# A change to a kernel

A Trainium2 kernel in raw Bass. Each change is traced through the code before it is run; then its result is given, and at the end why.

## The inputs

From the reference program:

~~~python
D_MODEL = 1024
BATCH = 1
SEQ = 512
DEPTH = 2
N_MIXERS = 2
N_MLA_LAYERS = (DEPTH + 1) // 2
N_DIFF_LAYERS = DEPTH // 2
MLA_NOPE = 128
MLA_ROPE = 64
MLA_V = 128
MLA_HEADS = D_MODEL // MLA_V
MLA_Q_LORA = 384
MLA_KV_LORA = 256
MLA_ROPE_THETA = 10000.0
DIFF_HEAD_DIM = 64
DIFF_HEADS = D_MODEL // (2 * DIFF_HEAD_DIM)
DIFF_ROT_DIM = DIFF_HEAD_DIM // 4
ROPE_THETA = 500000.0
D_FF = 4 * D_MODEL
Q_BLOCK = 128
DEEPNORM_ALPHA = (2 * DEPTH) ** 0.25
DEEPNORM_BETA = (8 * DEPTH) ** -0.25
LN_EPS = 1e-5
RMS_EPS = 1e-6
CHUNK = 64
FOX_HEADS = 8
FOX_HEAD_DIM = D_MODEL // FOX_HEADS
RET_HEADS = 4
RET_QK_DIM = D_MODEL // RET_HEADS
RET_V_DIM = 2 * D_MODEL // RET_HEADS
D_FF_2 = -(-8 * D_MODEL // (3 * 256)) * 256
ROPE_BASE = 10000.0
EPS = 1e-6
N_FOX_LAYERS = (DEPTH + 1) // 2
N_RET_LAYERS = DEPTH // 2
_drawn_inputs = setup_inputs
def setup_inputs(seed=0):
    out = dict(first_inputs(seed))
    for name, value in second_inputs(seed + 1).items():
        if name != "x":
            out[name + "_2"] = value
    return out
def setup_inputs(seed=0):
    import zlib
    import numpy as np
    out = dict(_drawn_inputs(seed))
    spreads = {}
    factors = {'mla_q_norm': 8.0,
     'mla_kv_norm': 8.0,
     'diff_lambda_q2': 8.0,
     'diff_subln': 5.651,
     'final_norm_2': 23.687,
     'norm_ffn_2': 2.692,
     'norm_mix_2': 2.89}
    for name, (base, spread) in spreads.items():
        noise = np.random.default_rng([zlib.crc32(name.encode()), seed]).standard_normal(out[name].shape)
        drawn = base * np.exp(spread * noise) if base else spread * noise
        out[name] = __import__('jax').numpy.asarray(drawn.astype(out[name].dtype))
    for name, factor in factors.items():
        out[name] = (out[name] * factor).astype(out[name].dtype)
    return out
~~~

## The kernel

This version passes the check below. Parts that the changes do not touch are left out, as marked.

~~~python
import math
from contextlib import ExitStack
import concourse.bass as bass
import numpy as np
from concourse import mybir
F32 = mybir.dt.float32
F32R = mybir.dt.float32r
I32 = mybir.dt.int32
ACT = mybir.ActivationFunctionType
ALU = mybir.AluOpType
AX = mybir.AxisListType.X
P = 128
T = 512
TT = T // P
D = 1024
KC = D // P
PAIRS = 4
NOPE, ROPE, MV = 128, 64, 128
# ... lines 19 to 24 left out
ALPHA = 4 ** 0.25
LN_EPS, RMS_EPS = 1e-5, 1e-6
LAMBDA_INIT = 0.8 - 0.6 * math.exp(-0.3)
MLA_SCALE = (NOPE + ROPE) ** -0.5
DIFF_SCALE = 64 ** -0.5
FOX_SCALE = 128 ** -0.5
RET_SCALE = RDK ** -0.5
# ... lines 32 to 35 left out
ROWS = {}
for _name, _n in (("ln_mix_g", 16), ("ln_mix_b", 16), ("ln_ffn_g", 16), ("ln_ffn_b", 16), ("norm_mix_2", 16),
                  ("norm_ffn_2", 16), ("mla_q_norm", 3), ("mla_kv_norm", 2), ("diff_subln", 1)):
    ROWS[_name] = (sum(n for _, n in ROWS.values()), _n)
NROWS = sum(n for _, n in ROWS.values())
# ... lines 41 to 45 left out
PACKED = {q: P * (q * (q + 1) // 2) for q in range(TT)}
# ... lines 47 to 67 left out
def plan():
# ... lines 69 to 71 left out
    def done(name, *parts):
# ... lines 73 to 157 left out
def after(names, by=1):
    return [UNITS[INDEX[n] + by][0] for n in names]
# ... lines 160 to 172 left out
    def upto(name, n):
        return sem(name), n + COUNTED.get(name, (name, 0))[1]
    m.sem, m.upto = sem, upto
# ... lines 176 to 181 left out
    m.x_tok = tok[:, :].rearrange("p (t d) -> p t d", t=TT)
# ... lines 183 to 191 left out
    m.rows = view(0, P)
# ... lines 193 to 195 left out
    m.tmp = view(7936, 1536, 3)
# ... lines 197 to 201 left out
    m.rb_q = view(9472, 512)
# ... lines 203 to 207 left out
    m.ident, m.causal, m.tri = (m.consts[:, P * n:P * n + P] for n in range(3))
# ... lines 209 to 225 left out
def weight(m, names, width, kc):
    s = slot(names)
    return tuple(w[:, s, 0:width].rearrange("p (k n) -> p k n", k=kc) for w in (m.w_hi, m.w_lo))
def sp_program(m, sp):
# ... lines 230 to 233 left out
    def load(names, parts, i=None):
        if INDEX[names[0]] >= 2:
            sp.wait_ge(*m.upto("w_lo_ready", along(i, [INDEX[n] - 1 for n in names])))
        for dst, src in parts:
            sp.dma_start(dst, src).then_inc(s(f"w_landed{slot(names)}"), 16)
    def cols(w, first, n):
        return w.rearrange("(k p) n -> p k n", p=P)[:, :, bass.ds(first, n)]
    def rows(w, first, n, c0=0, c1=D):
        return w.rearrange("(k p) n -> p k n", p=P)[:, bass.ds(first, n), c0:c1]
    def wide(names, w, firsts, i=None):
        load(names, [(raw(names, 0, 2048, KC), cols(w, along(i, firsts) if i is not None else firsts[0], 256))], i)
# ... lines 245 to 253 stand in the diff
                  (pe_cols[:, :, 128:256], cols(d["mla_w_dq"][0], 0, P))])
    for name, (at, n) in ROWS.items():
        v = d[name]
        v = v.rearrange("l (k p) -> (l k) p", p=P)
        sp.dma_start(m.rows[at:at + n, :], v).then_inc(s("rows_in"), 16)
    sp.dma_start(m.pos.bitcast(I32), d["positions"].broadcast_to([P, T])).then_inc(s("pos_in"), 16)
    wide(["cq"], d["mla_w_dq"][0], [P])
    def mla_pair(p):
        n = [f"mla.p{p}"]
        uq = raw(n, 0, 1152, 3)
        parts = [(uq[:, :, at:at + width], cols(d["mla_w_uq"][0], p * 2 * (NOPE + ROPE) + first, width)) for at, first, width in
                 ((0, 0, NOPE), (NOPE, NOPE + ROPE, NOPE), (2 * NOPE, NOPE, ROPE), (2 * NOPE + ROPE, 2 * NOPE + ROPE, ROPE))]
        load(n, parts + [(raw(n, 1152, 1024, 2), cols(d["mla_w_ukv"][0], p * 512, 512))])
    mla_pair(0)
    for n, x in enumerate(("q1", "k1", "q2", "k2")):
        sp.dma_start(m.lam_in[:, n, :], d[f"diff_lambda_{x}"].broadcast_to([P, 64])).then_inc(s("lam_in"), 16)
    sp.dma_start(m.wf[:, :, 0:8], cols(d["fox_w_in_2"][0], 3 * D, 8)).then_inc(s("wf_in"), 16)
    sp.dma_start(m.wf[:, :, 8:P], cols(d["fox_w_in_2"][0], 3 * D + 8 - P, P - 8)).then_inc(s("wf_in"), 16)
    sp.dma_start(m.b_f[:, :], d["fox_b_f_2"].broadcast_to([P, 8])).then_inc(s("wf_in"), 16)
# ... lines 273 to 308 left out
    def positions_again():
        sp.wait_ge(*m.upto("mla_rope_made", 2))
        sp.dma_start(m.pos.bitcast(I32), d["positions"].broadcast_to([P, T])).then_inc(s("pos_in"), 16)
# ... lines 312 to 317 left out
    sp.wait_ge(*m.upto("diff_acc", 8 * PAIRS))
    sp.dma_start(m.sel[0:8, :, :], d["c_sel"]).then_inc(s("sel_in"), 16)
    with sp.Fori(0, PAIRS - 1) as i:
        ps = range(1, PAIRS)
# ... lines 322 to 326 left out
    sp.wait_ge(*m.upto("fox_wf_lo", 1))
# ... lines 328 to 340 left out
    def ret_out(hs, i=None):
        for half in range(2):
            names = [f"ret.o{half}{h}" for h in hs]
            first = i * 4 if i is not None else 4 * hs[0]
            load(names, [(raw(names, 0, 2048, 4), rows(w_out, first, 4, 512 * half, 512 * half + 512))], i)
    load(["ret.q0"], [(raw(["ret.q0"], 0, 2048, KC), cols(w_in, 0, 256))])
    for name, first in (("k0", D), ("v00", 2 * D)):
        wide([f"ret.{name}"], w_in, [first])
    sp.wait_ge(*m.upto("ret_norm_sums", 1))
    sp.dma_start(m.ret_tables, d["c_ret"]).then_inc(s("ret_tables_in"), 16)
    for name, first in (("v10", 2 * D + 256), ("g00", 4 * D), ("g10", 4 * D + 256)):
# ... lines 352 to 357 left out
    for t in range(TT):
        sp.wait_ge(*m.upto("out_rows", 2 * (t + 1)))
        sp.dma_start(d["out"][0, t * P:(t + 1) * P, :], m.x_tok[:, t, :]).then_inc(s("out_stored"), 16)
    sp.wait_ge(*m.upto("out_stored", 16 * TT))
# ... lines 362 to 377 left out
def pe_weights(m, pe, names, i=None):
    pe.wait_ge(*m.upto("w_lo_ready", along(i, [INDEX[n] + 1 for n in names])))
def pe_features(m, pe, out, w, c0, x, kc, ready=None, done="blocks_done"):
    mm = m.nc.tensor.matmul
    for k in range(kc):
        if ready:
            ready(k)
        hi, lo = w[0][:, k, c0:c0 + P], w[1][:, k, c0:c0 + P]
        mm(out, hi, x[0][:, k, :], start=k == 0, stop=False)
        mm(out, hi, x[1][:, k, :], start=False, stop=False)
        last = mm(out, lo, x[0][:, k, :], start=False, stop=k == kc - 1)
    last.then_inc(m.sem(done), 1)
# ... lines 390 to 395 left out
        last = mm(out, lo, w[0][:, k, c0:c0 + n], start=False, stop=k == kc - 1)
    return last
def pe_first_blocks(m, pe, t, blocks):
    mm = m.nc.tensor.matmul
    for k in range(KC):
        pe.wait_ge(*m.upto(f"{t}_h_hi", k + 1))
        for out, w, c0 in blocks:
            mm(out, w[0][:, k, c0:c0 + P], m.h_hi[:, k, :], start=k == 0, stop=False)
            mm(out, w[1][:, k, c0:c0 + P], m.h_hi[:, k, :], start=False, stop=False)
    for k in range(KC):
        pe.wait_ge(*m.upto(f"{t}_h_lo", k + 1))
        for out, w, c0 in blocks:
            last = mm(out, w[0][:, k, c0:c0 + P], m.h_lo[:, k, :], start=False, stop=k == KC - 1)
            if k == KC - 1:
                last.then_inc(m.sem("blocks_done"), 1)
def pe_sums(m, squares, out):
    for t in range(TT):
        for n, sq in enumerate(squares):
# ... lines 414 to 418 left out
        last = m.nc.tensor.matmul(out[:, t * P:(t + 1) * P], m.ones[:, :], m.diag[:, t, :], start=True, stop=True)
    return last
def h_ready(m, pe, t):
    def ready(k):
        pe.wait_ge(*m.upto(f"{t}_h_hi", k + 1))
        pe.wait_ge(*m.upto(f"{t}_h_lo", k + 1))
    return ready
def pe_start(m, pe):
# ... lines 427 to 448 stand in the diff
        pe_sums(m, [m.sq[:, j, :] for j in range(first, first + count)], b[n][:, 0:TT]).then_inc(s("lat_sums"), 1)
    for n in range(2):
        pe.wait_ge(*m.upto("lat_diag", TT * (n + 1)))
        pe_spread(m, b[n]).then_inc(s("lat_spread"), 1)
def pe_turn(m, pe, t, c):
    s, b, nc = m.sem, m.bank, m.nc
    pe.wait_ge(*m.upto(f"{t}_probs", c(4, 4)))
    for kbs in ((0,), (1, 3), (2,)):
        for kb in kbs:
            bank, at = TURN_AT[kb]
            for q in range(kb, TT):
                src = m.probs[:, PACKED[q] + kb * P:PACKED[q] + kb * P + P]
                last = nc.tensor.transpose(b[bank][:, at + (q - kb) * P:at + (q - kb) * P + P], src, m.ident)
# ... lines 462 to 467 left out
        last = nc.tensor.matmul(out[:, kb * P:T], m.v[:, kb, j * P:(j + 1) * P], m.turned[:, TURNED[kb]:TURNED[kb] + w],
                                start=n == 0, stop=n == 3, skip_group_check=True)
    last.then_inc(s(f"{t}_values"), 1)
def pe_pairs(m, pe, t):
    s, b, mm = m.sem, m.bank, m.nc.tensor.matmul
    u0, u1, o_bank = b[5], b[6], b[7]
    h = (m.h_hi, m.h_lo)
    q_lat, kv_lat = (m.act_hi[:, 2:5, :], m.act_lo[:, 2:5, :]), (m.act_hi[:, 0:2, :], m.act_lo[:, 0:2, :])
    heads_out = (m.act_hi[:, 5:7, :], m.act_lo[:, 5:7, :])
    def step(i, ps, project, attend):
        first = ps[0] == 0
        def left(sem, per, more):
            pe.wait_ge(*m.upto(f"{t}_{sem}", along(i, [per * p + more for p in ps])))
        def left_before(sem, per, more):
            pe.wait_ge(*m.upto(f"{t}_{sem}", along(i, [per * (p - 1) + more for p in ps])))
# ... lines 483 to 485 left out
        def per_head(j, back=1):
            def c(per, more):
                return along(i, [per * (2 * (p - back) + j) + more for p in ps])
            return c
        def unit(x):
            return [f"mla.p{p}" if t == "mla" else f"{t}.{x}{p}" for p in ps]
        def parts(x):
# ... lines 493 to 501 stand in the diff
            pe_weights(m, pe, unit("k"))
            pe_first_blocks(m, pe, t, [(u0[:, :], weight(m, unit("q"), 2048, KC), 0), (u1[:, :], weight(m, unit("k"), 2048, KC), 0)])
        def queries(j):
            if first:
                pass
            elif j == 1:
                left("q_in", 2, 1)
            elif ps[0] == 1:
                left_before("v_in", TT, TT)
            elif ps[0] > 1:
                output_added(5)
            if t == "mla":
                if j == 0:
                    pe_weights(m, pe, unit("q"), i)
                pe_features(m, pe, q_bank[j][:, :], parts("q"), j * NOPE, q_lat, 3)
            else:
                if j == 0:
                    pe_weights(m, pe, unit("q"), i)
                pe_features(m, pe, q_bank[j][:, :], weight(m, unit("q"), 2048, KC), j * P, h, KC)
        def keys(j):
            if first:
                pass
            elif j == 1:
                left("k_in", 2, 1)
            elif ps[0] == 1:
                left_before("v_in", TT, TT)
            elif ps[0] > 1:
                output_added(6)
            if t == "mla":
                pe_features(m, pe, k_bank[j][:, :], parts("k"), j * (NOPE + MV), kv_lat, 2)
            else:
                if j == 0:
# ... lines 534 to 549 stand in the diff
                w = tuple(a.rearrange("p k (j n) -> p k j n", j=2)[:, :, :, NOPE:NOPE + MV] for a in parts("k"))
                for k in range(2):
                    hi, lo = (a[:, k, tile * P:(tile + 1) * P] for a in kv_lat)
                    mm(out, hi, w[0][:, k], start=k == 0, stop=False)
                    mm(out, hi, w[1][:, k], start=False, stop=False)
                    last = mm(out, lo, w[0][:, k], start=False, stop=k == 1)
            else:
                last = pe_tokens(m, pe, out, weight(m, unit("v"), 2048, KC), h, KC, tile)
# ... lines 558 to 567 stand in the diff
                out = b[bank][:, at:at + w]
                if t == "diff":
                    half = slice(64 * n, 64 * n + 64)
                    if (n, bank) == (1, 2):
                        pe.wait_ge(*m.upto("diff_scores", per_head(j, back)(2 * TT, nth)))
                    mm(out, m.q[half, j, tile], m.k[half, j, 0:w], start=True, stop=True).then_inc(s("diff_scores"), 1)
                    continue
                last = mm(out, m.q[:, j, tile], m.k[:, j, 0:w], start=True, stop=t != "mla")
                if t == "mla":
                    half = slice(ROPE * j, ROPE * j + ROPE)
                    last = mm(out, m.q_pe[half, tile], m.k_pe[half, 0:w], start=False, stop=True)
                last.then_inc(s(f"{t}_scores"), 1)
        def attention(j):
            c = per_head(j)
            pe_turn(m, pe, t, c)
            if j == 1:
# ... lines 584 to 589 stand in the diff
            if t == "diff" and attend:
                pe.wait_ge(*m.upto("diff_o_sq", per_head(j)(1, 1)))
                pe_sums(m, [m.tmp[:, 1, :]], o_bank[:, 0:TT]).then_inc(s("diff_sub_sums"), 1)
        def head_spread(j):
            if t == "diff" and attend:
                pe.wait_ge(*m.upto("diff_sub_diag", per_head(j)(TT, TT)))
                pe_spread(m, o_bank).then_inc(s("diff_sub_spread"), 1)
        def output():
            names = [f"{t}.o{p - 1}" for p in ps]
            pe_weights(m, pe, names, i)
            if project:
                left("v_in", TT, TT)
            left_before("o_lo", 2, 2)
            banks = output_banks(t)
            for n in range(KC):
                if n >= len(banks):
                    left_before("acc", KC, n - len(banks) + 1)
                pe_features(m, pe, b[banks[n % len(banks)]][:, :], weight(m, names, 2048, 2), n * P, heads_out, 2)
        gates = pe_fox_gates(m, pe) if t == "fox" and first else [lambda: None] * 5
        if first and t != "mla":
            queries_and_keys()
        elif project:
            queries(0), keys(0)
        if attend:
            attention(0), scores(1)
        if project:
            queries(1), gates[0]()
        head_sums(0)
        if project:
# ... lines 619 to 626 stand in the diff
        if project:
            values(0)
        head_sums(1)
        if project:
            values(1), gates[2](), values(2)
# ... lines 632 to 639 stand in the diff
        pe.wait_ge(*m.upto("lat_lo", 5))
    step(None, [0], True, False)
    step(None, [1], True, True)
    with pe.Fori(0, PAIRS - 2) as i:
        step(i, list(range(2, PAIRS)), True, True)
    step(None, [PAIRS], False, True)
def pe_fox_gates(m, pe):
    s, b, mm, nc = m.sem, m.bank, m.nc.tensor.matmul, m.nc
    def norm_sums_and_logits():
        pe_norm_sums(m, pe, "fox", b[4])
        pe.wait_ge(*m.upto("fox_wf_lo", 1))
        pe_features(m, pe, b[2][:, :], (m.wf_hi, m.wf_lo), 0, (m.h_hi, m.h_lo), KC, done="fox_logits")
# ... lines 652 to 684 left out
        last = m.nc.tensor.matmul(b[1][:, :], m.ones[:, :], m.sq[:, k, :], start=k == 0, stop=k == KC - 1)
# ... lines 686 to 717 left out
def pe_swiglu(m, pe, t):
    s, b = m.sem, m.bank
    h = (m.h_hi, m.h_lo)
    def wide(x, gs, i, j):
        first = x == "g" and gs[0] == 0 and j == 0
        names = [f"{t}.{x}{g}" for g in gs]
        if j == 0:
            pe_weights(m, pe, names, i)
        if gs[0]:
            pe.wait_ge(*m.upto(f"{t}_{x}_in", along(i, [2 * g + j - 1 for g in gs])))
        pe_features(m, pe, b[j + 2 * (x == "u")][:, :], weight(m, names, 2048, KC), j * P, h, KC, h_ready(m, pe, t) if first else None)
# ... lines 729 to 768 left out
def pe_retention(m, pe):
    s, b, mm, nc = m.sem, m.bank, m.nc.tensor.matmul, m.nc
    h = (m.h_hi, m.h_lo)
    def step(i, hs, project, attend):
        first = hs[0] == 0
        def left(sem, per, more):
            pe.wait_ge(*m.upto(f"ret_{sem}", along(i, [per * x + more for x in hs])))
        def left_before(sem, per, more):
            pe.wait_ge(*m.upto(f"ret_{sem}", along(i, [per * (x - 1) + more for x in hs])))
# ... lines 778 to 787 left out
        def tokens(x, half):
            names = [f"ret.{x}{half}{n}" for n in hs]
            pe_weights(m, pe, names, i)
            for t in range(TT):
# ... lines 792 to 802 left out
                pe_tokens(m, pe, b[(0, 1, 6, 7)[t]][:, 0:256], weight(m, names, 2048, KC), h, KC, t).then_inc(s("blocks_done"), 1)
        def scores():
            left_before("k_roped", 1, 1)
            for kb in (0, 1, 3, 2):
                bank, at = TURN_AT[kb]
                if kb == 2 and hs[0] > 1:
                    pe.wait_ge(*m.upto("ret_acc", along(i, [KC * (n - 2) + 5 for n in hs])))
                for j in range(2):
                    last = mm(b[2 + bank][:, at:at + T - kb * P], m.k[:, j, kb * P:(kb + 1) * P], m.q[:, j, kb * P:T],
                              start=j == 0, stop=j == 1)
                last.then_inc(s("ret_scores"), 1)
# ... lines 814 to 889 left out
def act_split(m, act, names, i=None):
    n0, sl = INDEX[names[0]], slot(names)
    width = SLOT if names[0].startswith("mla.p") else 2048
    act.wait_ge(*m.upto(f"w_landed{sl}", along(i, [LANDED[INDEX[n]] for n in names])))
    if n0 >= 2:
        act.wait_ge(*m.upto("blocks_done", along(i, [UNIT_DONE[UNITS[INDEX[n] - 2][0]] for n in names])))
    m.nc.scalar.activation(m.w_hi[:, sl, 0:width], m.w_raw[:, sl, 0:width], ACT.Copy).then_inc(m.sem("w_hi_ready"), 1)
def act_rope(m, act, t, steps):
    s, run = m.sem, m.nc.scalar.activation
# ... lines 899 to 901 left out
    run(m.rope_sin[:, :], m.ang, ACT.Sin, scale=m.rope_cols[:, c + 1:c + 2]).then_inc(s(f"{t}_rope_made"), 1)
    run(m.turns, m.ang, ACT.Abs).then_inc(s(f"{t}_rope_abs"), 1)
    act.wait_ge(*m.upto(f"{t}_rope_abs", 1))
    run(m.rope_cos[:, :], m.turns, ACT.Sin, scale=-1.0, bias=m.eps[:, 2:3]).then_inc(s(f"{t}_rope_made"), 1)
# ... lines 906 to 917 stand in the diff
    act_split(m, act, ["cq"])
    def latent(n, bank, name, part, gain, at):
        act.wait_ge(*m.upto("blocks_done", BLOCK[name, part]))
        if n == 0:
            act.wait_ge(*m.upto("cols_in", 1))
        run(m.act_hi[:, n, :], bank[:, :], ACT.Copy, scale=col(m, gain, at)).then_inc(s("lat_hi"), 1)
        run(m.sq[:, n, :], bank[:, :], ACT.Square).then_inc(s("lat_sq"), 1)
    latent(0, b[0], "kv", 0, "mla_kv_norm", 0)
    latent(1, b[1], "kv", 1, "mla_kv_norm", 1)
    latent(2, b[3], "pe", 1, "mla_q_norm", 0)
    act_split(m, act, ["mla.p0"])
    latent(3, b[4], "cq", 0, "mla_q_norm", 1)
    latent(4, b[5], "cq", 1, "mla_q_norm", 2)
    for n, width in enumerate((KVL, QL)):
# ... lines 932 to 934 left out
    for n, (bank, rows) in enumerate(((b[0], m.rb[:, :]), (b[1], m.rb_q))):
        act.wait_ge(*m.upto("lat_spread", n + 1))
        run(rows, bank[:, :], ACT.Copy).then_inc(s("lat_rows"), 1)
def act_std(m, act, t, bank):
    s, run = m.sem, m.nc.scalar.activation
    act.wait_ge(*m.upto(f"{t}_norm_sums", 1))
    run(m.std[:, 0:TT], bank[:, 0:TT], ACT.Sqrt, scale=1 / D, bias=m.eps[:, 1:2]).then_inc(s(f"{t}_norm_std"), 1)
def act_rows(m, act, t, bank):
    act.wait_ge(*m.upto(f"{t}_norm_spread", 1))
    m.nc.scalar.activation(m.rb[:, :], bank[:, :], ACT.Copy).then_inc(m.sem(f"{t}_norm_in"), 1)
def act_input(m, act, t, done, count, gain, row):
    s, run = m.sem, m.nc.scalar.activation
    for k in range(KC):
        act.wait_ge(*m.upto(done, count + k + 1))
        run(m.h_hi[:, k, :], m.x[:, k, :], ACT.Copy, scale=col(m, gain, KC * row + k)).then_inc(s(f"{t}_h_hi"), 1)
        run(m.sq[:, k, :], m.x[:, k, :], ACT.Square).then_inc(s(f"{t}_sq"), 1)
def act_layernorm(m, act, t, to, shift, row, second):
    s, run = m.sem, m.nc.scalar.activation
# ... lines 953 to 956 left out
    if to == "fox":
        act.wait_ge(*m.upto("wf_in", 48))
        run(m.wf_hi, m.wf[:, :, :], ACT.Copy).then_inc(s("fox_wf_hi"), 1)
    act.wait_ge(*m.upto(f"{t}_sums", 1))
    run(m.rb[:, :], m.bank[1][:, :], ACT.Sqrt, scale=1 / D, bias=m.eps[:, 0:1]).then_inc(s(f"{t}_std"), 1)
    for k in range(KC):
# ... lines 963 to 968 left out
        run(m.h_hi[:, k, :], m.x[:, k, :], ACT.Copy, scale=col(m, "norm_mix_2", k)).then_inc(s("fox_h_hi"), 1)
def act_pairs(m, act, t):
    s, b, run = m.sem, m.bank, m.nc.scalar.activation
    u0, u1, o_bank = b[5], b[6], b[7]
    def step(i, ps, project, attend):
        last = {p: (f"{t}.o{p - 1}" if p else f"{t}.v0" if t != "mla" else "mla.p0") for p in ps}
        def per_head(j, back=1):
# ... lines 976 to 978 left out
        def exps(j, back=1):
            c = per_head(j, back)
            maps = 2 if t == "diff" else 1
            for q, n, bank, at, end in score_tiles(t):
                w = (q + 1) * P
                out = (m.probs, m.probs2)[n][:, PACKED[q]:PACKED[q] + w]
                src = out if t == "fox" else b[bank][:, at:at + w]
# ... lines 986 to 988 left out
        def turned(j):
            for n, w in enumerate((512, 512, 256)):
                act.wait_ge(*m.upto(f"{t}_turned", per_head(j)(3, n + 1)))
                run(m.turned[:, 512 * n:512 * n + w], b[n][:, 0:w], ACT.Copy).then_inc(s(f"{t}_turned_in"), 1)
        def head_out(j):
            act.wait_ge(*m.upto(f"{t}_values", per_head(j)(1, 1)))
            if t == "diff":
                run(m.tmp[:, 0, :], o_bank[:, :], ACT.Copy).then_inc(s("diff_o_raw"), 1)
                run(m.tmp[:, 1, :], o_bank[:, :], ACT.Square).then_inc(s("diff_o_sq"), 1)
            else:
                run(m.act_hi[:, 5 + j, :], o_bank[:, :], ACT.Copy).then_inc(s(f"{t}_o_hi"), 1)
        def head_std(j):
            if t == "diff" and attend:
                act.wait_ge(*m.upto("diff_sub_sums", per_head(j)(1, 1)))
                run(m.std[:, 0:TT], o_bank[:, 0:TT], ACT.Sqrt, scale=1 / 128, bias=m.eps[:, 1:2]).then_inc(s("diff_sub_std"), 1)
        def head_hi(j):
            if t == "diff" and attend:
                act.wait_ge(*m.upto("diff_o_taken", per_head(j)(1, 1)))
# ... lines 1007 to 1022 stand in the diff
            turned(0), head_out(0), exps(1)
        head_std(0)
        if project and t != "mla" and not (t == "fox" and ps[0] == 0):
            split([f"{t}.v{p}" for p in ps])
        head_hi(0)
        if attend:
            turned(1), head_out(1)
        if project and t != "mla" and not (t == "fox" and ps[0] == 0):
            split([f"{t}.o{p - 1}" for p in ps] if attend else [f"{t}.q1"])
        if project:
            values([0, 1])
        head_std(1)
        if project:
            values([2])
        head_hi(1)
        if project:
# ... lines 1039 to 1054 stand in the diff
        step(i, list(range(2, PAIRS)), True, True)
    step(None, [PAIRS], False, True)
def act_fox_gates(m, act, split_v, split_q):
    s, b, run = m.sem, m.bank, m.nc.scalar.activation
# ... lines 1059 to 1061 left out
    run(m.c_rows[0:8, :], b[2][0:8, :], ACT.Copy).then_inc(s("fox_logit_rows"), 1)
# ... lines 1063 to 1067 left out
    run(e, e, ACT.Exp, scale=-1.0).then_inc(s("fox_gate_steps"), 1)
# ... lines 1069 to 1072 left out
    run(m.c_rows[0:8, :], b[0][0:8, :], ACT.Copy, scale=-1.0).then_inc(s("fox_c_rows"), 1)
def act_fox_sums(m, act):
    s = m.sem
    for n in range(8):
        act.wait_ge(*m.upto("fox_c_spread", n + 1))
        m.nc.scalar.activation(m.neg_c[:, n, :], m.bank[4 + 3 * (n % 2)][:, :], ACT.Copy).then_inc(s("fox_neg_c"), 1)
def act_relu_mlp(m, act, t):
    s, b, run = m.sem, m.bank, m.nc.scalar.activation
# ... lines 1081 to 1104 left out
def act_swiglu(m, act, t, last):
    s, b, run = m.sem, m.bank, m.nc.scalar.activation
# ... lines 1107 to 1114 left out
    def up(gs, i=None):
        act_split(m, act, after([f"{t}.u{g}" for g in gs]), i)
        for j in range(2):
            act.wait_ge(*m.upto(f"{t}_prod", along(i, [2 * g + j + 1 for g in gs])))
            run(m.act_hi[:, 2 * (gs[0] % 2) + j, :], m.prod[:, j, :], ACT.Copy).then_inc(s(f"{t}_a_hi"), 1)
# ... lines 1120 to 1130 left out
def act_retention(m, act):
    s, b, run = m.sem, m.bank, m.nc.scalar.activation
    def step(i, hs, project, attend):
        def left_before(sem, per, more):
            act.wait_ge(*m.upto(f"ret_{sem}", along(i, [per * (x - 1) + more for x in hs])))
        def split(names):
            act_split(m, act, names, i)
# ... lines 1138 to 1152 left out
        if attend:
            for c in range(4):
                left_before("turned", 4, c + 1)
                run(m.act_hi[:, c, :], b[2 + c][:, :], ACT.Copy).then_inc(s("ret_o_hi"), 1)
        if project:
            for x in "vg":
                for half in range(2):
# ... lines 1160 to 1164 left out
                    for t in range(TT):
                        act.wait_ge(*m.upto("blocks_done", block_done(i, names, t)))
                        out = (m.rv if x == "v" else m.rg)[:, t, 256 * half:256 * half + 256]
                        run(out, b[(0, 1, 6, 7)[t]][:, 0:256], ACT.Copy if x == "v" else ACT.Silu, scale=m.rcol[:, t:t + 1])\
                            .then_inc(s(f"ret_{x}_in"), 1)
# ... lines 1170 to 1177 left out
def act_end(m, act):
    s, b, run = m.sem, m.bank, m.nc.scalar.activation
# ... lines 1180 to 1183 left out
    run(m.std[:, 0:TT], m.row_sum[:, 0:TT], ACT.Sqrt, scale=1 / D, bias=m.eps[:, 1:2]).then_inc(s("out_std"), 1)
# ... lines 1185 to 1191 left out
    run = m.nc.scalar.activation
# ... lines 1193 to 1209 left out
def dve_rope(m, dve, t, n_in):
# ... lines 1211 to 1213 left out
    def done(ins):
# ... lines 1215 to 1225 left out
        done(v.scalar_tensor_tensor(out=m.ang, in0=m.turns, scalar=-part, in1=m.ang, op0=ALU.mult, op1=ALU.add))
    done(v.tensor_scalar(m.ang, m.ang, -3.1415925, 3.1415925, ALU.max, ALU.min))
def dve_rstd(m, dve, t, count=1, per=1):
# ... lines 1229 to 1231 left out
    for k in range(TT):
        v.tensor_scalar(m.diag[:, k, :], m.ident, m.rcol[:, k:k + 1], None, ALU.mult).then_inc(s(f"{t}_diag"), 1)
def dve_rotate(m, dve, out, src, swapped, turned, sem_steps, before):
    s, v = m.sem, m.nc.vector
    for n in range(4):
        v.tensor_copy(swapped[32 * n:32 * n + 32, :], src[32 * (n ^ 1):32 * (n ^ 1) + 32, :]).then_inc(s(sem_steps), 1)
    v.tensor_tensor(turned, src, m.rope_cos[:, :], ALU.mult).then_inc(s(sem_steps), 1)
    dve.wait_ge(*m.upto(sem_steps, before(4)))
    v.tensor_tensor(swapped, swapped, m.rope_sin[:, :], ALU.mult).then_inc(s(sem_steps), 1)
    dve.wait_ge(*m.upto(sem_steps, before(6)))
    return v.tensor_tensor(out, turned, swapped, ALU.add)
def dve_start(m, dve):
    s, b, v = m.sem, m.bank, m.nc.vector
    v.memset(m.ones[:, :], 1.0).then_inc(s("set_up"), 1)
    v.memset(m.mean_w[:, :], 1.0 / D).then_inc(s("set_up"), 1)
# ... lines 1247 to 1253 stand in the diff
        dve.wait_ge(*m.upto("lat_sq", n + 1))
        v.scalar_tensor_tensor(out=m.act_lo[:, n, :], in0=bank[:, :], scalar=col(m, gain, at), in1=m.act_hi[:, n, :].bitcast(F32),
                               op0=ALU.mult, op1=ALU.subtract).then_inc(s("lat_lo"), 1)
    latent(0, b[0], "mla_kv_norm", 0)
# ... lines 1258 to 1260 left out
    dve_rotate(m, dve, m.k_pe, b[2][:, :], m.tmp[:, 0, :], m.tmp[:, 1, :], "k_pe_steps", lambda n: n).then_inc(s("k_pe_in"), 1)
# ... lines 1262 to 1264 left out
    for n in range(2):
# ... lines 1266 to 1271 left out
        for k in range(TT):
            v.tensor_scalar(m.diag[:, k, :], m.ident, m.rcol[:, at + k:at + k + 1], None, ALU.mult).then_inc(s("lat_diag"), 1)
# ... lines 1274 to 1279 left out
def dve_sum_chunk(m, dve, t, done, count, k):
    s, v = m.sem, m.nc.vector
    dve.wait_ge(*m.upto(done, count + k + 1))
# ... lines 1283 to 1287 left out
def dve_layernorm(m, dve, t, to, gain, shift, row):
# ... lines 1289 to 1299 left out
    for k in range(KC):
        v.scalar_tensor_tensor(out=m.x[:, k, :], in0=m.x[:, k, :], scalar=col(m, gain, KC * row + k), in1=m.rb[:, :],
                               op0=ALU.mult, op1=ALU.mult).then_inc(s(f"{t}_scaled"), 1)
# ... lines 1303 to 1314 left out
def dve_input_low(m, dve, t, gain, row, k):
    s, v = m.sem, m.nc.vector
    dve.wait_ge(*m.upto(f"{t}_h_hi", k + 1))
    v.scalar_tensor_tensor(out=m.h_lo[:, k, :], in0=m.x[:, k, :], scalar=col(m, gain, KC * row + k),
                           in1=m.h_hi[:, k, :].bitcast(F32), op0=ALU.mult, op1=ALU.subtract).then_inc(s(f"{t}_h_lo"), 1)
# ... lines 1320 to 1338 left out
def dve_pairs(m, dve, t, then):
    s, b, v = m.sem, m.bank, m.nc.vector
    u0, u1, o_bank = b[5], b[6], b[7]
    def step(i, ps, project, attend):
        def per_head(j, back=1):
# ... lines 1344 to 1349 left out
        def maxima(j, back=1):
            c = per_head(j, back)
            for nth, (q, n, bank, at, end) in enumerate(score_tiles(t)):
                w = (q + 1) * P
                dve.wait_ge(*m.upto(f"{t}_scores", c(TT * maps, end)))
                if t == "fox":
# ... lines 1356 to 1358 left out
                    src = m.probs[:, PACKED[q]:PACKED[q] + w]
# ... lines 1360 to 1362 left out
                else:
                    src = b[bank][:, at:at + w]
# ... lines 1365 to 1367 left out
                v.tensor_reduce(m.neg_max[:, maps * q + n:maps * q + n + 1], src, AX, ALU.max, negate=True).then_inc(s(f"{t}_neg_max"), 1)
        def normalize(j, back=1, nths=range(TT)):
            c = per_head(j, back)
            for nth in nths:
# ... lines 1372 to 1378 left out
                if t == "diff":
                    second = m.probs2[:, PACKED[q]:PACKED[q] + w]
                    v.tensor_scalar(second, second, rec[:, 1:2], m.lam[:, 5:6], ALU.mult, ALU.mult).then_inc(s("diff_second"), 1)
                    dve.wait_ge(*m.upto("diff_second", c(TT, nth + 1)))
                    v.scalar_tensor_tensor(out=out, in0=out, scalar=rec[:, 0:1], in1=second, op0=ALU.mult, op1=ALU.add).then_inc(s("diff_probs"), 1)
                else:
                    v.tensor_scalar(out, out, rec, None, ALU.mult).then_inc(s(f"{t}_probs"), 1)
        def take(x, j):
# ... lines 1387 to 1391 left out
            if t == "diff":
                n = [2 * p + j for p in ps]
                scale = DIFF_SCALE if x == "q" else 1.0
                swapped, turned = (m.rtmp[:, 2 * (x == "k") + e, :] for e in range(2))
                if ps[0] or j:
                    dve.wait_ge(*m.upto(f"diff_{x}_in", along(i, n)))
                steps = f"diff_{x}_steps"
                v.scalar_tensor_tensor(out=turned, in0=bank[:, :], scalar=scale, in1=m.rope_cos[:, :], op0=ALU.mult, op1=ALU.mult).then_inc(s(steps), 1)
                v.stream_shuffle(swapped, bank[:, :], ROT_SWAP).then_inc(s(steps), 1)
                dve.wait_ge(*m.upto(steps, along(i, [3 * a + 2 for a in n])))
                v.scalar_tensor_tensor(out=swapped, in0=swapped, scalar=scale, in1=m.rope_sin[:, :], op0=ALU.mult, op1=ALU.mult).then_inc(s(steps), 1)
                dve.wait_ge(*m.upto(steps, along(i, [3 * a + 3 for a in n])))
                v.tensor_tensor(out[:, j, :], turned, swapped, ALU.add).then_inc(s(f"diff_{x}_in"), 1)
                return
            rows = m.rb_q if t == "mla" and x == "q" else m.rb[:, :]
            scale = 1.0 if x == "k" else MLA_SCALE if t == "mla" else FOX_SCALE
            v.scalar_tensor_tensor(out=out[:, j, :], in0=bank[:, :], scalar=scale, in1=rows, op0=ALU.mult, op1=ALU.mult)\
                .then_inc(s(f"{t}_{x}_in"), 1)
        def take_rotated():
# ... lines 1411 to 1417 stand in the diff
                       lambda n: along(i, [6 * p + n for p in ps])).then_inc(s("mla_pe_in"), 1)
        def head_low(j):
            dve.wait_ge(*m.upto(f"{t}_o_hi", per_head(j)(1, 1)))
            src = m.tmp[:, 2, :] if t == "diff" else o_bank[:, :]
            v.tensor_tensor(m.act_lo[:, 5 + j, :], src, m.act_hi[:, 5 + j, :].bitcast(F32), ALU.subtract).then_inc(s(f"{t}_o_lo"), 1)
        def head_rstd(j):
            if t == "diff" and attend:
                dve.wait_ge(*m.upto("diff_sub_std", per_head(j)(1, 1)))
                dve_rstd(m, dve, "diff_sub", per_head(j)(1, 1))
        def head_norm(j):
            dve.wait_ge(*m.upto("diff_sub_spread", per_head(j)(1, 1)))
            dve.wait_ge(*m.upto("diff_o_raw", per_head(j)(1, 1)))
            v.scalar_tensor_tensor(out=m.tmp[:, 2, :], in0=m.tmp[:, 0, :], scalar=m.lam[:, 6:7], in1=o_bank[:, :],
                                   op0=ALU.mult, op1=ALU.mult).then_inc(s("diff_o_taken"), 1)
            head_low(j)
        if t == "fox" and ps[0] == 0:
            dve_fox_gates(m, dve, take)
        if t == "mla" and ps[0] == 0:
# ... lines 1436 to 1441 stand in the diff
            maxima(1), normalize(1)
        head_rstd(0)
        if project and not (t == "fox" and ps[0] == 0):
# ... lines 1445 to 1451 stand in the diff
                head_norm(0)
            if t != "diff":
                head_low(1)
        if project and t == "diff":
            take("k", 1)
        head_rstd(1)
        if attend and t == "diff":
# ... lines 1459 to 1461 left out
        if project:
            maxima(0, back=0)
        if project and not attend:
            normalize(0, back=0)
        if attend:
            banks = output_banks(t)
# ... lines 1468 to 1482 left out
def dve_fox_gates(m, dve, take):
# ... lines 1484 to 1486 left out
    for t in range(TT):
        v.scalar_tensor_tensor(out=m.gate_f[:, 0, t, :], in0=b[2][:, 8 * t:8 * t + 8], scalar=m.rcol[:, t:t + 1], in1=m.b_f[:, :],
                               op0=ALU.mult, op1=ALU.add).then_inc(s("fox_z"), 1)
# ... lines 1490 to 1496 left out
    v.tensor_tensor(e, e, rec, ALU.mult).then_inc(s("fox_log1p"), 1)
# ... lines 1498 to 1507 left out
def dve_lambda(m, dve):
# ... lines 1509 to 1515 left out
    v.tensor_scalar(m.lam[:, 6:7], col(m, "diff_subln", 0), 1.0 - LAMBDA_INIT, None, ALU.mult).then_inc(s("lam_steps"), 1)
# ... lines 1517 to 1519 left out
    v.tensor_scalar(m.lam[:, 5:6], m.lam[:, 4:5], LAMBDA_INIT, -1.0, ALU.add, ALU.mult).then_inc(s("lam_steps"), 1)
    dve.wait_ge(*m.upto("lam_steps", 3))
def dve_relu_mlp(m, dve, t, norm, then):
    s, b, v = m.sem, m.bank, m.nc.vector
    def up(gs, i=None):
        for j in range(2):
            dve.wait_ge(*m.upto(f"{t}_relu", along(i, [2 * g + j + 1 for g in gs])))
            v.tensor_tensor(m.square[:, j, :], m.relu[:, j, :], m.relu[:, j, :], ALU.mult).then_inc(s(f"{t}_squared"), 1)
# ... lines 1528 to 1549 left out
def dve_swiglu(m, dve, t, then):
    s, b, v = m.sem, m.bank, m.nc.vector
    def gate(gs, i=None):
# ... lines 1553 to 1555 left out
        for j in range(2):
# ... lines 1557 to 1559 left out
            v.tensor_tensor(m.gate[:, j, :], b[j][:, :], m.rb[:, :], ALU.mult).then_inc(s(f"{t}_g_in"), 1)
    def up(gs, i=None):
        at = 2 * (gs[0] % 2)
        for j in range(2):
            dve.wait_ge(*m.upto("blocks_done", block_done(i, [f"{t}.u{g}" for g in gs], j)))
            v.tensor_tensor(m.up[:, j, :], b[2 + j][:, :], m.rb[:, :], ALU.mult).then_inc(s(f"{t}_u_in"), 1)
# ... lines 1566 to 1587 left out
def dve_retention(m, dve, then):
    s, b, v = m.sem, m.bank, m.nc.vector
    def step(i, hs, project, attend):
        def left_before(sem, per, more):
            dve.wait_ge(*m.upto(f"ret_{sem}", along(i, [per * (x - 1) + more for x in hs])))
        def take(x):
            out, scale = (m.q, 1.0) if x == "q" else (m.k, RET_SCALE)
# ... lines 1595 to 1718 left out
    mla = 10000.0 ** (-np.arange(0, ROPE, 2) / ROPE)
# ... lines 1720 to 1748 left out
~~~

## The check

Each version is built for the chip and then run in the instruction-level simulator with its race detector on. The run must end, and the outputs must be finite and agree with the reference within bounds. A version can fail by a data race, a semaphore race, a deadlock, NaN or inf, wrong values, a read of memory that it has not written, or a refusal by the build. The simulator fills memory that was never written with NaN and refuses most reads of bytes that still belong to an earlier tile. The race detector takes semaphore waits and drains, with what follows from them, as order. Queue order serves between TensorE's matmuls and transposes, except in the row-tile case below; on another engine it does not order a compute instruction's write after an earlier compute instruction's read, whatever the distance. It also counts as data races, when nothing orders them, two engines on one PSUM bank and 32-partition quadrant, reads included; two matmuls from different row tiles of one tiling mode into one bank and quadrant; and two Pool instructions in which different Q7 cores both read or both write the same 16 partitions, the cores being counted from each operand's start partition. A wait on an engine's compute instruction covers its earlier compute instructions. Most reads of SBUF or PSUM bytes last written under another tensor's name are refused, padding included.

## Change 1, to the kernel above

~~~diff
--- before.py
+++ after.py
@@ -245,9 +245,9 @@
     def tall(names, w, firsts, i=None):
         load(names, [(raw(names, 0, 2048, 2), rows(w, along(i, firsts) if i is not None else firsts[0], 2))], i)
     sp.dma_start(m.consts[:, :], d["c_square"]).then_inc(s("consts_in"), 16)
+    wide(["kv"], d["mla_w_dkv"][0], [0])
     for t in range(TT):
         sp.dma_start(m.x_tok[:, t, :], d["x"][0, t * P:(t + 1) * P, :]).then_inc(s("x_in"), 16)
-    wide(["kv"], d["mla_w_dkv"][0], [0])
     pe_cols = m.w_raw[:, slot(["pe"]), 0:2048].rearrange("p (k n) -> p k n", k=KC)
     load(["pe"], [(pe_cols[:, :, 0:64], cols(d["mla_w_dkv"][0], KVL, ROPE)),
                   (pe_cols[:, :, 64:128], cols(d["mla_w_dkv"][0], KVL, ROPE)),
@@ -427,22 +427,22 @@
     s, b, nc = m.sem, m.bank, m.nc
     h = (m.h_hi, m.h_lo)
     pe.wait_ge(*m.upto("consts_in", 16))
-    pe.wait_ge(*m.upto("x_in", 16 * TT))
-    for k in range(KC):
-        for t in range(TT):
+    for t in range(TT):
+        pe.wait_ge(*m.upto("x_in", 16 * (t + 1)))
+        for k in range(KC):
             last = nc.tensor.transpose(b[k][:, t * P:(t + 1) * P], m.x_tok[:, t, k * P:(k + 1) * P], m.ident)
-        last.then_inc(s("x_turned"), 1)
-    ready = h_ready(m, pe, "mla")
-    for n, name in enumerate(("kv", "pe", "cq")):
+            if t == TT - 1:
+                last.then_inc(s("x_turned"), 1)
+    pe_weights(m, pe, ["kv"])
+    pe.wait_ge(*m.upto("x_scaled", 2))
+    pe_first_blocks(m, pe, "mla", [(b[j][:, :], weight(m, ["kv"], 2048, KC), j * P) for j in range(2)])
+    pe.wait_ge(*m.upto("rows_in", 16 * len(ROWS)))
+    pe.wait_ge(*m.upto("x_scaled", KC))
+    nc.tensor.transpose(b[7][:, 0:NROWS], m.rows[0:NROWS, :], m.ident[0:NROWS, 0:NROWS]).then_inc(s("cols_turned"), 1)
+    for n, name in enumerate(("pe", "cq")):
         pe_weights(m, pe, [name])
         for j in range(2):
-            k = 2 * n + j
-            pe.wait_ge(*m.upto("mla_h_lo", k + 1))
-            pe_features(m, pe, b[k][:, :], weight(m, [name], 2048, KC), j * P, h, KC, ready if k == 0 else None)
-            if k == 0:
-                pe.wait_ge(*m.upto("rows_in", 16 * len(ROWS)))
-                pe.wait_ge(*m.upto("mla_h_lo", KC))
-                nc.tensor.transpose(b[7][:, 0:NROWS], m.rows[0:NROWS, :], m.ident[0:NROWS, 0:NROWS]).then_inc(s("cols_turned"), 1)
+            pe_features(m, pe, b[2 + 2 * n + j][:, :], weight(m, [name], 2048, KC), j * P, h, KC)
     pe.wait_ge(*m.upto("set_up", 2))
     for n, (first, count) in enumerate(((0, 2), (2, 3))):
         pe.wait_ge(*m.upto("lat_lo", first + count))
@@ -493,9 +493,9 @@
             sl = slot(unit(x))
             at, n, k = (0, 1152, 3) if x == "q" else (1152, 1024, 2)
             return tuple(w[:, sl, at:at + n].rearrange("p (k n) -> p k n", k=k) for w in (m.w_hi, m.w_lo))
-        q_bank, k_bank, v_bank = (u0, u0), (u1, u1), (u0, u1)
+        q_bank, k_bank, v_bank, rotated_bank = (u0, u0), (u1, u1), (u0, u1), u0
         if first and t == "mla":
-            q_bank, k_bank = (u0, b[4]), (u1, o_bank)
+            q_bank, k_bank, v_bank, rotated_bank = (u0, b[4]), (u1, o_bank), (b[2], b[3]), b[1]
         elif first:
             q_bank, k_bank, v_bank = (u0, b[0]), (u1, b[1]), (o_bank, u1)
         def queries_and_keys():
@@ -534,16 +534,17 @@
                     pe_weights(m, pe, unit("k"), i)
                 pe_features(m, pe, k_bank[j][:, :], weight(m, unit("k"), 2048, KC), j * P, h, KC)
         def rotated_queries():
-            left("q_in", 2, 1 if first else 2)
-            pe_features(m, pe, u0[:, :], parts("q"), 2 * NOPE, q_lat, 3)
+            if first:
+                pe.wait_ge(*m.upto("lat_rows", 2))
+            else:
+                left("q_in", 2, 2)
+            pe_features(m, pe, rotated_bank[:, :], parts("q"), 2 * NOPE, q_lat, 3)
         def values(tile):
             if tile == 0 and t != "mla":
                 pe_weights(m, pe, unit("v"), i)
-            if tile == 0 and t == "mla":
-                left("pe_in", 1, 1)
-            elif tile == 0 and not first:
-                left("q_in", 2, 2)
-            elif tile == 2:
+            if tile == 0 and not first:
+                left("pe_in", 1, 1) if t == "mla" else left("q_in", 2, 2)
+            elif tile == 2 and not (first and t == "mla"):
                 left("k_in", 2, 1 if first else 2)
             out = v_bank[tile // 2][:, 256 * (tile % 2):256 * (tile % 2) + 256]
             if t == "mla":
@@ -558,10 +559,13 @@
             last.then_inc(s("blocks_done"), 1)
         def scores(j, back=1):
             ready = left_before if back else left
-            ready("q_in", 2, 2 if first else j + 1)
-            ready("k_in", 2, 2 if first else j + 1)
+            second = first and t != "mla"
+            ready("q_in", 2, 2 if second else j + 1)
+            ready("k_in", 2, 2 if second else j + 1)
             if t == "mla":
                 ready("pe_in", 1, 1)
+            if t == "mla" and first:
+                left("v_in", TT, TT)
             for nth, (q, n, bank, at, _) in enumerate(score_tiles(t)):
                 w = (q + 1) * P
                 tile = slice(q * P, (q + 1) * P)
@@ -584,6 +588,8 @@
                 pe.wait_ge(*m.upto("diff_o_taken" if t == "diff" else f"{t}_o_lo", c(1, 0)))
             elif ps[0] > 1:
                 output_added(7)
+            else:
+                left_before("k_in", 2, 2)
             left_before("v_in", TT, TT)
             pe_values(m, pe, t, c, j, o_bank)
         def head_sums(j):
@@ -619,8 +625,6 @@
             keys(1), gates[1]()
             if t == "mla":
                 rotated_queries()
-                if first:
-                    scores(0, back=0)
         head_spread(0)
         if attend:
             attention(1)
@@ -632,8 +636,7 @@
         head_spread(1)
         if project:
             values(3), gates[3](), gates[4]()
-            if not (first and t == "mla"):
-                scores(0, back=0)
+            scores(0, back=0)
         if attend:
             output()
     if t == "mla":
@@ -906,12 +909,17 @@
 def act_start(m, act):
     s, b, run = m.sem, m.bank, m.nc.scalar.activation
     act_split(m, act, ["kv"])
+    def residual(k):
+        act.wait_ge(*m.upto("mla_h_lo", k + 1))
+        run(m.x[:, k, :], b[k][:, :], ACT.Copy, scale=ALPHA).then_inc(s("x_scaled"), 1)
     for k in range(KC):
         act.wait_ge(*m.upto("x_turned", k + 1))
         run(m.h_hi[:, k, :], b[k][:, :], ACT.Copy).then_inc(s("mla_h_hi"), 1)
-        run(m.x[:, k, :], b[k][:, :], ACT.Copy, scale=ALPHA).then_inc(s("x_scaled"), 1)
-        if k == 3:
-            act_split(m, act, ["pe"])
+        if k >= 4:
+            residual(k - 4)
+    act_split(m, act, ["pe"])
+    for k in range(4, KC):
+        residual(k)
     act.wait_ge(*m.upto("cols_turned", 1))
     run(m.cols[:, :], b[7][:, 0:NROWS], ACT.Copy).then_inc(s("cols_in"), 1)
     act_rope(m, act, "mla", ROPE_STEPS)
@@ -1007,16 +1015,19 @@
                 run(m.act_hi[:, 5 + j, :], m.tmp[:, 2, :], ACT.Copy).then_inc(s("diff_o_hi"), 1)
         def values(tiles):
             names = [f"mla.p{p}" if t == "mla" else f"{t}.v{p}" for p in ps]
+            banks = (u0, u1) if ps[0] else (b[2], b[3]) if t == "mla" else (o_bank, u1)
             for tile in tiles:
                 part = tile | 1
                 act.wait_ge(*m.upto("blocks_done", block_done(i, names, f"v{part}" if t == "mla" else part)))
-                src = (o_bank if ps[0] == 0 and t != "mla" else u0, u1)[tile // 2][:, 256 * (tile % 2):256 * (tile % 2) + 256]
+                src = banks[tile // 2][:, 256 * (tile % 2):256 * (tile % 2) + 256]
                 scale = 1.0 if t == "diff" else m.rcol[:, tile:tile + 1]
                 run(m.v[:, tile, :], src, ACT.Copy, scale=scale).then_inc(s(f"{t}_v_in"), 1)
         def split(names):
             act_split(m, act, names, i)
         if t == "mla" and attend:
             split([f"mla.o{p - 1}" for p in ps] if project else after(["mla.o3"]))
+        if t == "mla" and project and not attend:
+            split(["mla.p1"])
         if t == "fox" and ps[0] == 0:
             act_fox_gates(m, act, lambda: split(["fox.v0"]), lambda: split(["fox.q1"]))
         if attend:
@@ -1039,16 +1050,15 @@
             values([3])
             if t == "fox" and ps[0] == 0:
                 act_fox_sums(m, act)
+            if t != "mla" and not attend:
+                split([f"{t}.k1"])
             exps(0, back=0)
-            if t == "mla":
+            if t == "mla" and attend:
                 split([f"mla.p{p + 1}" if p < PAIRS - 1 else f"mla.o{p}" for p in ps])
-            else:
+            elif attend:
                 done = [last[p] for p in ps]
-                if attend:
-                    split(after(done, 1))
-                    split(after(done, 2))
-                else:
-                    split([f"{t}.k1"])
+                split(after(done, 1))
+                split(after(done, 2))
     step(None, [0], True, False)
     step(None, [1], True, True)
     with act.Fori(0, PAIRS - 2) as i:
@@ -1247,7 +1257,7 @@
     for n, value in enumerate((LN_EPS, RMS_EPS, math.pi / 2)):
         v.memset(m.eps[:, n:n + 1], value).then_inc(s("set_up"), 1)
     for k in range(KC):
-        dve.wait_ge(*m.upto("x_scaled", k + 1))
+        dve.wait_ge(*m.upto("mla_h_hi", k + 1))
         v.tensor_tensor(m.h_lo[:, k, :], b[k][:, :], m.h_hi[:, k, :].bitcast(F32), ALU.subtract).then_inc(s("mla_h_lo"), 1)
     dve_rope(m, dve, "mla", 1)
     def latent(n, bank, gain, at):
@@ -1411,7 +1421,8 @@
             dve.wait_ge(*m.upto("blocks_done", block_done(i, unit("q"), "pe")))
             if ps[0]:
                 dve.wait_ge(*m.upto("mla_pe_in", along(i, ps)))
-            v.scalar_tensor_tensor(out=m.tmp[:, 2, :], in0=u0[:, :], scalar=MLA_SCALE, in1=m.rb_q, op0=ALU.mult, op1=ALU.mult)\
+            src = u0 if ps[0] else b[1]
+            v.scalar_tensor_tensor(out=m.tmp[:, 2, :], in0=src[:, :], scalar=MLA_SCALE, in1=m.rb_q, op0=ALU.mult, op1=ALU.mult)\
                 .then_inc(s("mla_pe_scaled"), 1)
             dve.wait_ge(*m.upto("mla_pe_scaled", along(i, [p + 1 for p in ps])))
             dve_rotate(m, dve, m.q_pe, m.tmp[:, 2, :], m.tmp[:, 0, :], m.tmp[:, 1, :], "mla_pe_steps",
@@ -1436,6 +1447,8 @@
             dve.wait_ge(*m.upto("lat_rows", 2))
         if project and not (t == "fox" and ps[0] == 0):
             take("q", 0), take("k", 0)
+        if t == "mla" and not attend:
+            take_rotated()
         if attend:
             if t != "diff":
                 head_low(0)
@@ -1445,7 +1458,7 @@
             take("q", 1)
             if t != "diff":
                 take("k", 1)
-        if project and t == "mla":
+        if project and attend and t == "mla":
             take_rotated()
         if attend:
             if t == "diff":
~~~

### Trace

1. The hunks in order.
   - SP: the `kv` load goes ahead of the four `x_in` DMAs.
   - `pe_start`: transposes run t outside, k inside, with `x_in` waited at 16, 32, 48, 64. `kv` uses `pe_first_blocks` into b0/b1 after `x_scaled` 2, then `cols_turned` into b7, then `pe` and `cq` into b2..b5.
   - `pe_pairs`: in MLA step 0, values use b2/b3 and rotated queries use b1.
   - `rotated_queries`, `values`: first-step waits change.
   - `scores`: first MLA waits are q_in 1, k_in 1, pe_in 1, v_in 4.
   - `attention`: step 1 gains `left_before("k_in", 2, 2)` before b7.
   - Schedule: `scores(0, back=0)` always follows `values(3)`.
   - `act_start`: residual copies trail by four and wait on `mla_h_lo`; the `pe` split moves.
   - `act_pairs`: the value source becomes b2/b3, the `mla.p1` split moves to the top of step 0, and the `k1` split goes before the exps.
   - `dve_start` waits on `mla_h_hi`. `take_rotated` reads b1 and runs earlier in step 0.

2. SP order. `wide(["kv"])` has INDEX below 2, so `load` takes no wait. It touches its own w_raw slot and w_landed semaphore. The four x DMAs follow with no wait between them:
   `for t in range(TT): sp.dma_start(m.x_tok[:, t, :], ...).then_inc(s("x_in"), 16)`.
   The kv move is harmless.

3. The x_in waits. The old code waited once for `16 * TT` = 64, the full total. The new code does `pe.wait_ge(*m.upto("x_in", 16 * (t + 1)))`.
   - t=0: the wait is x_in >= 16, and transposes then read `m.x_tok[:, 0, ...]`. Can increments other than DMA 0's meet this wait? All four DMAs share x_in and may be in flight together, because SP never waits between them.
   - The Trainium skill's page on DMA bandwidth and descriptors says a transfer raises its semaphore by up to 16 separate engine increments, and that completion is not FIFO per issuing engine. It also says that with two DMAs in flight on one semaphore, a wait for 16·(k+1) can pass before DMA k has fully landed.
   - Example: DMA 0 has 15 of its engines done and DMA 1 has one done. The sum is 16 and PE proceeds while eight partitions of x_tok tile 0 are not written.
   - t=1: x_in >= 32 has the same problem with DMAs 2 and 3 in flight.
   - t=2: x_in >= 48 can be met with help from DMA 3.
   - t=3: x_in >= 64 is the total and is sound.
   Does something else order the x DMAs? The preceding `consts_in` wait concerns another DMA, and `pe_weights(["kv"])` comes after all transposes. Nothing printed does. Three waits can be met by different increments.

4. Comparison with other multi-DMA semaphores printed: rows_in is waited at `16 * len(ROWS)`, wf_in at 48 for three DMAs, out_stored at `16 * TT`. Each is a total. The second positions load waits for `mla_rope_made` before reusing pos_in. Weight loads wait on w_lo_ready before reusing a slot. None of these is a partial wait on unordered DMAs, so they do not clear step 3.

5. Transposes by bank. At t=3 each k gives one `x_turned` increment, so x_turned k+1 means b[k] is complete. PE then goes on to other banks. ACT reads b[k] for h_hi and DVE reads b[k] after mla_h_hi k+1. ACT's residual k reads b[k] only after mla_h_lo k+1. The engines never meet on one bank.

6. ACT loop. k=0..3 gives h_hi only; k=4 gives h_hi 4 then residual 0; k=7 gives residual 3; then the `pe` split and residuals 4..7. DVE needs only mla_h_hi, so residual 0's wait (h_lo 1) can always be met. No cycle.

7. kv blocks. PE waits x_scaled 2, which implies h_lo 2, so both readers of b0 and b1 are done. `pe_first_blocks` then waits h_hi and h_lo k by k. It raises blocks_done twice, first for block 0 then block 1, so the kv, pe, cq order is unchanged. The `cq` split waits for kv to be done, which PE reaches without it. x_scaled 8 frees b2..b7 before the columns transpose and the pe/cq blocks. This closes.

8. `dve_start` no longer waits x_scaled, yet DVE later adds into m.x. `dve.wait_ge(*m.upto("lat_sq", n + 1))` waits on an ACT instruction after all residuals, and such a wait covers earlier ACT writes. Closed.

9. MLA step 0 banks. q0 is in b5, k0 in b6, q1 in b4, k1 in b7. `lat_lo` 5 frees the latent banks, and its chain through lat_sq covers the b7 columns read. Rotated queries go to b1 after `lat_rows` 2, which is ACT's final read of b1. Values go to b2/b3, where b3's latent read is covered. DVE's k_pe read of b2 stands before left-out lines 1262 to 1264, where its remaining latents presumably sit; lat_lo 5 then covers it.

10. `scores(0, back=0)` waits q_in 1, k_in 1, pe_in 1, v_in 4. pe_in covers DVE's read of b1, and v_in 4 covers ACT's reads of b2/b3. b4 (q1) is not covered by q_in 1. The banks of `score_tiles("mla")` are left out, so whether b4 is among them cannot be settled. Turned tiles use b0..b2 and are written later.

11. DVE step 0: q0, k0, rotated, q1, k1. The rotated take waits for the "pe" block count, which PE reaches without DVE because q1 and k1 have their own banks. tmp was last read by the k_pe rotation; blocks_done chains through PE's lat_lo wait back past it. No cycle and no stale overwrite.

12. Step 1. `attention(0)` writes b7 after k_in 2, which is DVE's read of k1. `queries(0)` waits v_in 4 and writes b5, whose q0 reader was ordered by q_in 1. For fox and diff the extra k_in wait is already satisfied.

13. Splits. `mla.p1` at the top of step 0 waits for the blocks of the unit two earlier, `cq`, already done. The order p1, o0, p2 is kept. For fox and diff, `k1` needs v0's blocks, and values(3) precedes scores in PE, so splitting before the exps cannot block. SP lines between are left out, but the printed loads depend only on w_lo_ready.

14. Weighing. Buffers, banks and counts of the rearrangement close, apart from the unseen bank table. The fault is step 3: x_in waits of 16, 32 and 48 over four concurrent DMAs. It is structural, not dependent on a lucky schedule, and it is the first thing PE meets. It also implies a possible unordered read of x_tok, but the wait itself is what is ambiguous. The forecast is a semaphore race on x_in, with a data race on x_tok as the second candidate.

Verdict before the run: it fails with a semaphore race (chance of passing: 15 in 100).

### Result

The version failed with a semaphore race.

~~~text
SemaphoreRace: PE (I-2456) waits for semaphore $102 x_in >= 16, which can be met by SP (I-54) (incremented it to 16) and also by SP (I-57) (incremented it to 64): on hardware the wait may pass after either.
~~~

## Trying a fix

Step 3 found this fault: the message's PE wait `x_in >= 16` ($102) is met by SP I-54, likely tile 0's load, or by I-57, likely tile 3's. A repair must order each x load after the previous count. A wait on SP does that with no new semaphore.

~~~diff
--- before.py
+++ after.py
@@ -248,4 +248,6 @@
     wide(["kv"], d["mla_w_dkv"][0], [0])
     for t in range(TT):
+        if t:
+            sp.wait_ge(*m.upto("x_in", 16 * t))
         sp.dma_start(m.x_tok[:, t, :], d["x"][0, t * P:(t + 1) * P, :]).then_inc(s("x_in"), 16)
     pe_cols = m.w_raw[:, slot(["pe"]), 0:2048].rearrange("p (k n) -> p k n", k=KC)
~~~

Only tile 0 can raise `x_in` to 16, and SP issues each next load after the full earlier count, so PE's waits for 16, 32, 48 and 64 each name one set of loads. The total stays 64 and SP waits only on its own DMAs, so no cycle arises. The main risk is a second fault: the first MLA `scores` waits for `q_in` 1, which leaves DVE's read of q1 in b4 open if the unseen score table uses b4. Chance of passing: 77 in 100.

The patched version passed the check.

The run confirms that ordered increments clear the message; the b4 risk did not show, and the patched version was not run on a chip. It cures the fault with more order than needed: the four x loads no longer overlap, and SP issues later loads only after tile 2 has landed. "A repair must order each x load" is too strong: one semaphore per load would also do.

## Why change 1 failed

The rule comes from the message and from the Trainium skill's page on DMA bandwidth and descriptors: two DMAs in flight on one semaphore can fill each other's count, since the engines finish independently. Before the change PE waited once for 64, the total, which needs every increment.

A chip would be harmed too: PE could transpose partitions of `m.x_tok[:, 0, :]` that have not landed. The skill page reports stale partitions observed on trn2 for this pattern. This kernel on a chip was not run.

The trace in hindsight. The forecast was right, by the true cause. Step 3 decided it. Step 5 holds if "The engines never meet on one bank" is read as never at the same time: PE's transposes, ACT's `h_hi` copy, DVE's subtraction and ACT's residual all use b[k], in an order kept by `x_turned`, `mla_h_hi` and `mla_h_lo`. Steps 9 and 10 rested on left-out lines, namely the remaining DVE latents and the banks of `score_tiles("mla")`; step 13 on left-out SP lines. Step 13 is also wrong that the printed loads depend only on `w_lo_ready`: SP waits for `mla_rope_made` before the second positions load and for `diff_acc` before the load of `c_sel`. Neither changes the verdict. The patched version keeps all the lines that these steps weigh and passes, which settles those doubts for the checker.

To carry over. When one wait for the total of several DMAs is split into a wait per DMA, check whether those DMAs share a semaphore while in flight together; if they do, give each its own or issue each only after the previous count is full, because only the total of what is in flight says which data landed.
